# A change to a kernel

A Trainium2 kernel in raw Bass. Each change is traced through the code before it is run; then its result is given, and at the end why.

## The inputs

From the reference program:

~~~python
D_MODEL = 2048
BATCH = 1
SEQ = 256
DEPTH = 1
DEC_BATCH = 1
DEC_SEQ = 32
PAST_LEN = 128
CHUNK = 64
HEAD_DIM = 64
H_A = 12
KV_A = 4
H_IDX = 8
D_IDX = 64
TOPK_MAX = 256
H_B = 10
KV_B = 2
WINDOW = 128
B_PREV = WINDOW // CHUNK
H_C = 10
C_PREV = 8
C_REACH = C_PREV * CHUNK
C_MAX_REL = 256
D_MIX = (H_A + H_B + H_C) * HEAD_DIM
D_FF = 5504
N_BUCKETS = 32
T5_MAX_DIST = 1024
EPS = 1e-6
NEG = -1e30
ATTN_SCALE = HEAD_DIM ** -0.5
IDX_SCALE = (H_IDX * D_IDX) ** -0.5
SPLIT_WIDTHS = (H_A * HEAD_DIM, KV_A * HEAD_DIM, KV_A * HEAD_DIM, H_IDX * D_IDX, D_IDX, H_IDX,
                H_B * HEAD_DIM, KV_B * HEAD_DIM, KV_B * HEAD_DIM,
                H_C * HEAD_DIM, H_C * HEAD_DIM, H_C * HEAD_DIM)
D_IN = sum(SPLIT_WIDTHS)
kernel_name = 'hybrid_streaming_encoder_step'
_drawn_inputs = setup_inputs
def setup_inputs(seed: int = 0) -> dict:
    key = jax.random.key(seed)
    ks = jax.random.split(key, 20)
    nrm = lambda k, shape, s: jax.random.normal(k, shape, jnp.float32) * s
    n_b = min(WINDOW, PAST_LEN)
    n_c = min(C_REACH, PAST_LEN)
    return {
        'x_prompt': nrm(ks[0], (BATCH, SEQ, D_MODEL), 1.0),
        'x_sample': nrm(ks[1], (DEC_BATCH, DEC_SEQ, D_MODEL), 1.0),
        'cache_a_k': nrm(ks[2], (DEPTH, DEC_BATCH, PAST_LEN, KV_A, HEAD_DIM), 1.0),
        'cache_a_v': nrm(ks[3], (DEPTH, DEC_BATCH, PAST_LEN, KV_A, HEAD_DIM), 1.0),
        'cache_a_kidx': nrm(ks[4], (DEPTH, DEC_BATCH, PAST_LEN, D_IDX), 1.0),
        'cache_b_k': nrm(ks[5], (DEPTH, DEC_BATCH, n_b, KV_B, HEAD_DIM), 1.0),
        'cache_b_v': nrm(ks[6], (DEPTH, DEC_BATCH, n_b, KV_B, HEAD_DIM), 1.0),
        'cache_c_k': nrm(ks[7], (DEPTH, DEC_BATCH, n_c, H_C, HEAD_DIM), 1.0),
        'cache_c_v': nrm(ks[8], (DEPTH, DEC_BATCH, n_c, H_C, HEAD_DIM), 1.0),
        'w_in': nrm(ks[9], (DEPTH, D_MODEL, D_IN), D_MODEL ** -0.5),
        'w_out': nrm(ks[10], (DEPTH, D_MIX, D_MODEL), D_MIX ** -0.5),
        'qk_norm': 1.0 + nrm(ks[11], (DEPTH, 6, HEAD_DIM), 0.01),
        'sinks': nrm(ks[12], (DEPTH, H_B), 0.5),
        'c_rel_bias': nrm(ks[13], (DEPTH, 2 * C_MAX_REL + 1, H_C), 0.1),
        't5_rel_bias': nrm(ks[14], (N_BUCKETS, H_A + H_B), 0.1),
        'norm_gains': 1.0 + nrm(ks[15], (DEPTH, 3, D_MODEL), 0.01),
        'w_ffn_gate': nrm(ks[16], (DEPTH, 2, D_MODEL, D_FF), D_MODEL ** -0.5),
        'w_ffn_up': nrm(ks[17], (DEPTH, 2, D_MODEL, D_FF), D_MODEL ** -0.5),
        'w_ffn_down': nrm(ks[18], (DEPTH, 2, D_FF, D_MODEL), D_FF ** -0.5),
    }
def setup_inputs(seed=0):
    import zlib
    import numpy as np
    out = dict(_drawn_inputs(seed))
    spreads = {}
    factors = {'qk_norm': 5.254, 'sinks': 8.0, 'c_rel_bias': 7.729, 't5_rel_bias': 4.903}
    for name, (base, spread) in spreads.items():
        noise = np.random.default_rng([zlib.crc32(name.encode()), seed]).standard_normal(out[name].shape)
        drawn = base * np.exp(spread * noise) if base else spread * noise
        out[name] = __import__('jax').numpy.asarray(drawn.astype(out[name].dtype))
    for name, factor in factors.items():
        out[name] = (out[name] * factor).astype(out[name].dtype)
    return out
~~~

## The kernel

This version passes the check below. Parts that the changes do not touch are left out, as marked.

~~~python
from contextlib import ExitStack
import numpy as np
import concourse.bass as bass
from concourse import mybir
ALU = mybir.AluOpType
ACT = mybir.ActivationFunctionType
AX_X = mybir.AxisListType.X
F32 = mybir.dt.float32
F32R = mybir.dt.float32r
P = 128
HD = 64
CHUNK = 64
H_A, KV_A, H_IDX, H_B, KV_B, H_C = 12, 4, 8, 10, 2, 10
T5_BUCKETS, T5_MAX_DIST, C_MAX_REL = 32, 1024, 256
EPS = 1e-6
NEG = -1e30
# ... lines 17 to 19 left out
VEC = 3 * P
# ... lines 21 to 32 left out
        self.name, self.strips, self.tiles, self.n0, self.ld0 = name, strips, tiles, n0, ld0
        self.more = more
def plan_phases(d_tiles, f_tiles):
    phases, n, ld = [], 0, 0
# ... lines 37 to 42 left out
    for ffn in range(2):
# ... lines 44 to 57 left out
def encoder_step(nc, xp, xs, cak, cav, caki, cbk, cbv, cck, ccv, w_in, w_out, qk_norm, sinks, c_bias, t5_bias,
                 gains, w_gate, w_up, w_down, onehot,
                 yp, ys, pak, pav, paki, pbk, pbv, pck, pcv, sak, sav, saki, sbk, sbv, sck, scv):
    T_P, D = xp.shape[1:]
    T_S = xs.shape[1]
    PAST = cak.shape[2]
    D_IN = w_in.shape[2]
    D_FF = w_gate.shape[3]
    NT = T_P + T_S
    DT, FT = D // P, D_FF // P
# ... lines 68 to 70 left out
    phases = plan_phases(DT, FT)
# ... lines 72 to 86 left out
    with ctx:
        def sb(name, shape, dt=F32, scope=ctx):
            return scope.enter_context(nc.sbuf_tensor(name, shape, dt))
        def sem(name):
            return ctx.enter_context(nc.semaphore(name))
        xT = sb("xT", [P, DT, NT])
        h_hi = sb("h_hi", [P, DT, NT], F32R)
        h_lo = sb("h_lo", [P, DT, NT], F32R)
# ... lines 95 to 97 left out
        with ExitStack() as ffn_scope:
            gu_hi = sb("gu_hi", [P, thirds[0], NT], F32R, ffn_scope)
            gu_lo = sb("gu_lo", [P, thirds[0], NT], F32R, ffn_scope)
        o_hi = sb("o_hi", [P, 16, NT], F32R)
        o_lo = sb("o_lo", [P, 16, NT], F32R)
        ident = sb("ident", [P, P])
        mean_d = sb("mean_d", [P, P])
        mean_hd = sb("mean_hd", [P, P])
        mean_hd2 = sb("mean_hd2", [P, 2])
        eps = sb("eps", [P, 1])
        g_cols = sb("g_cols", [P, 3 * DT])
        qk_cols = sb("qk_cols", [P, 6])
        sink_rows = sb("sink_rows", [P, 2, 5])
        neg_sinks = sb("neg_sinks", [P, 2, 5])
        rstd = sb("rstd", [P, NT])
# ... lines 113 to 118 stand in the diff
        kt_i = sb("kt_i", [P, KEYS])
        kt_c = sb("kt_c", [P, KEYS])
        kc_cache = sb("kc_cache", [P, 5, P])
        v_a = sb("v_a", [P, 4, 2 * P])
        v_b = sb("v_b", [P, 4, P])
        with ExitStack() as scope:
            xrow = sb("xrow", [P, 3, D], F32, scope)
        with ExitStack() as scope:
            g_act = sb("g_act", [P, NT], F32, scope)
            g_sig = sb("g_sig", [P, NT], F32, scope)
            u_act = sb("u_act", [P, NT], F32, scope)
# ... lines 130 to 144 left out
        with ExitStack() as scope:
            flip = sb("flip", [P, P], F32, scope)
# ... lines 147 to 150 left out
            c_rows = sb("c_rows", [P, 3, H_C], F32, scope)
            cache_rows = sb("cache_rows", [P, 9, P], F32, scope)
            vec_t5 = sb("vec_t5", [H_A + H_B, VEC], F32, scope)
            vec_c = sb("vec_c", [H_C, VEC], F32, scope)
# ... lines 155 to 167 left out
        CACHE_TILES = [(cache_rows[:, 0, :], kt_a[:, 0, T_P:T_P + PAST]), (cache_rows[:, 1, :], kt_a[:, 1, T_P:T_P + PAST]),
                       (cache_rows[:, 2, :], kt_i[:, T_P:T_P + PAST]), (cache_rows[:, 3, :], kt_b[:, T_P:T_P + PAST])]
        CACHE_TILES += [(cache_rows[:, 4 + i, :], kc_cache[:, i, :]) for i in range(5)]
        psum = [ctx.enter_context(nc.psum_tensor(f"bank{b}", [P, 512], F32)) for b in range(8)]
        bank_w = psum[0:2]
# ... lines 173 to 175 left out
        bank_m = psum[7]
        vec_dram = nc.dram_tensor("bias_vectors", (H_A + H_B + H_C, VEC), F32, kind="Internal").ap()
# ... lines 178 to 181 left out
        used = sem("strip_multiplied")
        evac = sem("product_read")
# ... lines 184 to 186 left out
        gains_in = sem("gains_loaded")
        small_in = sem("small_inputs_loaded")
        cache_in = sem("cache_rows_loaded")
        vcache_in = sem("v_cache_loaded")
        pool_built = sem("pool_constants_cleared")
        consts = sem("constants_built")
# ... lines 193 to 199 stand in the diff
        hlo_rdy = sem("h_lo_ready")
        rstd_rdy = sem("x_rstd_ready")
        sig_rdy = sem("silu_ready")
        gu_rdy = sem("gated_ready")
        guh_rdy = sem("gated_hi_ready")
        gul_rdy = sem("gated_lo_ready")
        m_done = sem("misc_bank_written")
        m_free = sem("misc_bank_read")
# ... lines 208 to 237 left out
        iacc = sem("index_scores_summed")
        mask_rdy = sem("selection_ready")
        y_tr = sem("y_transposed")
        y_cp = sem("y_copied")
        y_out = [sem("y_stored0"), sem("y_stored1")]
        pe_passed = sem("narrow_product_begins")
# ... lines 244 to 249 stand in the diff
        KEY0 = [0, 0, T_P]
        CONSTS = 3
        def strip_no(ph, j, s):
            return j * 2 + (ph.n0 + s)
        def half_tiles(ph, half):
            return (slice(0, 8), slice(8, ph.tiles))[half ^ (ph.name == "wo")]
        def following(ph, j, s):
            if s == 0:
                return ph, j, 1
            if isinstance(j, int) and j == ph.strips // 2 - 1:
                return (ph.next, 0, 0) if ph.next else None
            return ph, j + 1, 0
        def bodies(eng, ph, body, peel_first=False, strips=2):
# ... lines 263 to 302 left out
        def norm_source(name):
            kt, z, g = {"ka0": (kt_a[:, 0, :], z_prep[:, 0, :], 1), "ka1": (kt_a[:, 1, :], z_prep[:, 1, :], 1),
                        "kb": (kt_b[:, :], z_prep[:, 8, :], 3), "kc": (kt_c[:, :], z_k[:, :], 5)}[name]
            return z, g, [(kt[:, 0:T_P], slice(0, T_P), slice(0, P)), (kt[:, T_P + PAST:KEYS], slice(T_P, NT), slice(0, P))]
        def scale_no(kind, b, p):
            return b + 1 if kind == "cb" else b * 2 + (p - 4)
        def set_squares(b, which):
# ... lines 310 to 315 stand in the diff
        def _(sp):
            sp.dma_start(xrow[0:T_S, 2, :], xs[0]).then_inc(xs_in, 16)
            def load_x(c):
                cols = slice(c * D // 4, (c + 1) * D // 4)
                sp.dma_start(xrow[:, 0:2, cols], xp[0, :, cols].rearrange("(t p) c -> p t c", p=P)).then_inc(x_in[c], 16)
            def pieces(ph, j, s):
                half = [slice(0, 8), slice(8, ph.tiles)]
                m = ph.more
                if ph.name == "up":
                    w = (w_gate if s == 0 else w_up)[0, m["ffn"]].rearrange("(k p) n -> p k n", p=P)
                    col = bass.ds(j * P + m["f0"] * P, P)
                    return [(raw[s][:, k, :], w[:, k, col]) for k in half]
                if ph.name == "down":
                    f0, f1 = m["f0"], m["f0"] + m["size"]
                    w = w_down[0, m["ffn"], f0 * P:f1 * P].rearrange("(k p) n -> p k n", p=P)
# ... lines 331 to 349 left out
            def load(ph, j, s, what=None):
# ... lines 351 to 353 left out
                for dst, src in what or pieces(ph, j, s):
                    sp.dma_start(dst, src).then_inc(ld[s], 16)
            for ph in phases:
                if ph.name in ("up", "down"):
                    first = 1 if ph.n0 == 0 else 0
# ... lines 359 to 416 left out
        def _(pe):
            def products(ph, j, s, rhs, ks, n, first_k, last_k, when=None):
                for k in ks:
# ... lines 420 to 425 left out
                    mm = pe.matmul(out, w_lo[s][:, k, :], hi, start=False, stop=(k == last_k))
                return mm
            def strip(ph, j, s, rhs, when=None, part=(0, None)):
                n = strip_no(ph, j, s)
                a, b = part[0], part[1] or ph.tiles
                if a == 0 and not (isinstance(n, int) and n < 2):
                    pe.wait_ge(evac, n - 1)
                if a < 8:
                    if a == 0:
                        pe.wait_ge(lo_rdy, n * 2 + 1)
                    mm = products(ph, j, s, rhs, range(a, min(b, 8)), n, 0, ph.tiles - 1, when)
                if b > 8:
                    if a <= 8:
                        pe.wait_ge(lo_rdy, n * 2 + 2)
                    mm = products(ph, j, s, rhs, range(max(a, 8), b), n, 0, ph.tiles - 1, when)
                if b == ph.tiles:
                    mm.then_inc(used, 1)
            def h_rhs(k):
                return h_hi[:, k, :], h_lo[:, k, :]
            def gu_rhs(k):
                return gu_hi[:, k, :], gu_lo[:, k, :]
            def o_rhs(k):
                return o_hi[:, k, :], o_lo[:, k, :]
            def misc_begin(m):
                if not (isinstance(m, int) and m == 0):
                    pe.wait_ge(m_free, m)
# ... lines 452 to 457 stand in the diff
                misc_begin(m)
                pe.matmul(bank_m[:, 0:NT], mean_hd[:, :], sq[:, :], start=True, stop=True).then_inc(m_done, 1)
            def set_sums(m, squares_done, keys, pairs):
                pe.wait_ge(set_sq, squares_done)
                misc_begin(m)
                if keys:
                    pe.matmul(bank_m[:, 0:NT], mean_hd[:, :], sq_set[0], start=True, stop=True)
                for p in pairs:
                    for r in range(3):
                        c = NT + scale_col(p, r)
                        mm = pe.matmul(bank_m[0:ROWS[r], c:c + 2], sq_set[1 + p][:, TOK[r]], mean_hd2[:, :], start=True, stop=True)
                mm.then_inc(m_done, 1)
            def turn_rows(m, tile, sample0):
                misc_begin(m)
                for t in range(2):
                    pe.transpose(bank_m[:, t * P:(t + 1) * P], tile[:, t * P:(t + 1) * P], ident[:, :])
                pe.transpose(bank_m[0:T_S, 2 * P:3 * P], tile[:, sample0:sample0 + T_S], ident[:, :]).then_inc(m_done, 1)
            def settled():
                pe.sem_inc(pe_passed, 1)
            def scores(U, r, b, q, kt):
# ... lines 478 to 481 left out
                for c in range(2):
                    half = slice(c * HD, (c + 1) * HD)
                    mm = pe.matmul(bank_s[c][0:ROWS[r], 0:NKEY[r]], q[half, TOK[r]],
                                   kt[half, KEY0[r]:KEY0[r] + NKEY[r]], start=True, stop=True)
                mm.then_inc(qk_done, 1)
            def turn_p(U, r, b):
# ... lines 488 to 493 left out
                for c in range(2):
                    if r < 2:
                        for kc in range(NKEY[r] // P):
                            o = (c * (NKEY[r] // P) + kc) * P
                            mm = pe.transpose(bank_t[b][:, o:o + P], s_buf[b][:, c, kc * P:(kc + 1) * P], ident[:, :])
                    else:
                        pe.transpose(bank_t[b][:, c * P:c * P + m], s_buf[b][0:m, c, 0:P], ident[0:m, 0:m])
                        mm = pe.transpose(bank_t[b][0:T_S, (2 + c) * P:(2 + c) * P + m], s_buf[b][0:m, c, P:P + T_S],
                                          ident[0:m, 0:m])
                mm.then_inc(t_done, 1)
            def out_v(U, r, b, pr, v):
# ... lines 505 to 508 left out
                cols = [slice(c * HD, (c + 1) * HD) for c in range(2)]
# ... lines 510 to 560 left out
            def prep_items(step):
                for it in PREP_ITEMS.get(step, []):
                    if it[0] == "n":
                        head_sum(misc_no[it], norm_no[it])
                    elif it[0] == "v":
                        tile, strips = {"va0": (2, 9), "va1": (3, 10), "vb": (9, 12)}[it[1]]
                        pe.wait_ge(evac, phase["prep"].n0 + strips)
# ... lines 568 to 575 left out
                    elif it[0] == "w":
                        misc_begin(misc_no[it])
                        pe.wait_ge(evac, phase["prep"].n0 + 6)
                        for t, (a, b) in enumerate(((0, P), (P, 2 * P), (2 * P, NT))):
                            mm = pe.transpose(bank_m[0:b - a, t * H_IDX:(t + 1) * H_IDX], zw[:, a:b], ident[0:H_IDX, 0:H_IDX])
                        mm.then_inc(m_done, 1)
                    elif it[0] == "i":
                        u = it[1]
                        r, t = idx_units[u]
                        pe.wait_ge(evac, phase["prep"].n0 + 5)
                        if u >= 2:
                            pe.wait_ge(irelu, u - 1)
                        for c in range(2):
                            half = slice(c * HD, (c + 1) * HD)
                            mm = pe.matmul(psum[2 + u % 2 * 2 + c][0:ROWS[r], 0:NKEY[r]],
                                           z_prep[half, 4 + t, TOK[r]], kt_i[half, KEY0[r]:KEY0[r] + NKEY[r]],
# ... lines 592 to 609 stand in the diff
                b = start_slot(TURNED)
                pe.transpose(b[:, 0:6], qk_rows[:, :], ident[0:6, 0:6]).then_inc(start_tr, 1)
                b = start_slot(TURNED + 1)
                pe.matmul(b[0:H_A + H_B, 0:VEC], t5_rows[:, :], hot[:, :], start=True, stop=True).then_inc(start_tr, 1)
# ... lines 614 to 632 stand in the diff
                    pe.wait_ge(y_cp, k - 1)
                for t in range(2):
                    pe.transpose(bank_t[s][:, t * P:(t + 1) * P], y_t[s][:, t * P:(t + 1) * P], ident[:, :])
                pe.transpose(bank_t[s][0:T_S, 2 * P:3 * P], y_t[s][:, T_P:NT], ident[:, :]).then_inc(y_tr, 1)
            def h_when(index):
                def when(k):
                    pe.wait_ge(hlo_rdy, DT * index + k + 1)
                return when
            gated = 0
            for ph in phases:
                if ph.name == "up":
                    if ph.more["first"]:
                        index = 2 * ph.more["ffn"]
# ... lines 646 to 658 stand in the diff
                elif ph.name == "down":
                    last = ph.tiles - 1
                    def gu_when(k, g=gated, last=last):
                        if k == 0:
                            pe.wait_ge(gul_rdy, g + last)
                        if k == last:
                            pe.wait_ge(gul_rdy, g + last + 1)
                    final = ph.next is None
                    def down_body(j, ph=ph, when=gu_when, final=final):
                        strip(ph, j, 0, gu_rhs, when)
                        if final and not (isinstance(j, int) and j == 0):
# ... lines 670 to 688 left out
                elif ph.name == "cb":
# ... lines 690 to 692 left out
                    def cb_body(i, ph=ph):
                        m = i * MISC_CB + (MISC_CB0 - MISC_CB)
                        pe.wait_ge(evac, i * 4 + ph.n0)
# ... lines 696 to 764 left out
        def _(act):
            act.dma_start(gain_rows[:, :], gains[0].rearrange("g (k p) -> (g k) p", p=P)).then_inc(gains_in, 16)
            def split(at, halves=(0, 1)):
                if at is None:
                    return
                ph, j, s = at
                n = strip_no(ph, j, s)
                if 0 in halves:
                    if ph.name == "wo":
                        act.wait_ge(ld_wo[s], j * (16 * WO_LOADS) + 16 * WO_LOADS)
                    else:
                        act.wait_ge(ld[s], j * 32 + (ph.ld0 * 32 + 32))
                    if halves == (0,) and ph.name == "wo" and j == 1:
                        act.wait_ge(part_used, 1)
                    elif not (isinstance(n, int) and n < 2):
                        act.wait_ge(used, n - 1)
                elif ph.name == "wo" and isinstance(j, int) and j == 1:
                    act.wait_ge(used, n - 1)
                for half in halves:
                    k = half_tiles(ph, half)
                    act.activation(w_hi[s][:, k, :], raw[s][:, k, :], ACT.Copy).then_inc(hi_rdy, 1)
            def h_tile(index, j):
                H = j + DT * index
                act.wait_ge(acc_rdy, H)
                act.activation(sqx[:, :], xT[:, j, :], ACT.Square).then_inc(sqx_rdy, 1)
                h_upper(index, j)
            def h_upper(index, j):
                act.activation(h_hi[:, j, :], xT[:, j, :], ACT.Copy, scale=g_cols[:, bass.ds(j + index * DT, 1)]).then_inc(hhi_rdy, 1)
            def x_norm(index):
                m = [0, 1, MISC_END][index]
                act.wait_ge(m_done, m + 1)
                if index:
                    act.wait_ge(rstd_rdy, index)
                act.activation(sd_x[:, :], bank_m[:, 0:NT], ACT.Sqrt, bias=eps[:, :]).then_inc(m_free, 1)
# ... lines 799 to 857 left out
            def prep_items(step):
                for it in PREP_ITEMS.get(step, []):
# ... lines 860 to 863 left out
                    elif it[0] == "v":
                        v, cols, _, _, _ = v_place(it[1])
# ... lines 866 to 870 left out
                    elif it[0] == "w":
                        act.wait_ge(m_done, misc_no[it] + 1)
                        act.activation(w_tok[:, 0:2, :], bank_m[:, 0:2 * H_IDX].rearrange("p (t c) -> p t c", t=2), ACT.Copy)
                        act.activation(w_tok[0:T_S, 2, :], bank_m[0:T_S, 2 * H_IDX:3 * H_IDX], ACT.Copy).then_inc(m_free, 1)
                    elif it[0] == "i":
                        u = it[1]
                        r, _ = idx_units[u]
# ... lines 878 to 884 left out
            def attention(body, kind, turn, split_half, tiles, sums):
                U = body * 6
                for k in range(8):
                    if k == 0 and kind == "cb":
                        act.wait_ge(v_out, body * 32 + VOUT_PREP * 32)
                        if not (isinstance(body, int) and body == 0):
                            act.wait_ge(pv_done, U)
                        place_v(turn, v_c, slice(0, P))
# ... lines 893 to 897 left out
                        out_hi(U, 0, tiles[0])
                    split_half(k + 1)
                    if k < 6:
                        exps(U, k, kind == "cb" and k >= 3, 1.0 if kind == "cb" else -1.0)
                    if k in sums:
# ... lines 903 to 916 stand in the diff
                    def body(j, ph=ph, F0=F0):
# ... lines 918 to 930 stand in the diff
                elif ph.name == "down" or ph.name == "wo":
                    index = 1 if ph.name == "down" else 2
                    h_after = ph.name == "wo" or (ph.more["last"] and ph.more["ffn"] == 0)
                    final = ph.next is None
                    def store_y(k, s):
                        act.wait_ge(y_tr, k + 1)
                        if not (isinstance(k, int) and k < 2):
                            act.wait_ge(y_out[s], (k - s) * 16)
                        act.activation(y_rows[:, s, 0:2, :], bank_t[s][:, 0:2 * P].rearrange("p (t c) -> p t c", t=2), ACT.Copy)
                        act.activation(y_rows[0:T_S, s, 2, :], bank_t[s][0:T_S, 2 * P:3 * P], ACT.Copy).then_inc(y_cp, 1)
# ... lines 941 to 943 left out
                        act.dma_start(ys[0][:, bass.ds(k * P, P)], y_rows[0:T_S, s, 2, :]).then_inc(y_out[s], 16)
                    def body(j, ph=ph, index=index, h_after=h_after, final=final):
                        for s in range(2):
# ... lines 947 to 959 left out
                            if h_after:
                                act.wait_ge(evac, strip_no(ph, j, s) + 1)
# ... lines 962 to 1005 left out
            for stored in y_out:
                act.wait_ge(stored, DT // 2 * 32)
        @block.vector
        def _(dve):
            steps = [0]
            def link(ins):
                steps[0] += 1
                ins.then_inc(dve_link, 1)
                dve.wait_ge(dve_link, steps[0])
            def split(at, halves=(0, 1)):
                if at is None:
                    return
                ph, j, s = at
                n = strip_no(ph, j, s)
                for half in halves:
                    k = half_tiles(ph, half)
# ... lines 1022 to 1033 stand in the diff
            def x_norm(index, n):
                m = [0, 1, MISC_END][index]
                dve.wait_ge(m_free, m + 1)
                if n:
                    dve.wait_ge(evac, n)
                dve.reciprocal(rstd[:, :], sd_x[:, :]).then_inc(rstd_rdy, 1)
                dve.wait_ge(rstd_rdy, index + 1)
            def read(n, s, dst, rows=slice(0, P), cols=slice(0, NT)):
                dve.wait_ge(used, n + 1)
                return dve.tensor_tensor(dst, bank_w[s][rows, cols], rstd[rows, cols], ALU.mult)
            def finish(name, m, q):
                z, gain, places = norm_source(name)
                dve.wait_ge(m_free, m + 1)
                if not (isinstance(q, int) and q == 0):
                    dve.wait_ge(qk_rdy, q)
                dve.reciprocal(rinv[:, :], sd[:, 0:NT]).then_inc(rinv_rdy, 1)
                dve.wait_ge(rinv_rdy, q + 1)
                for dst, cols, rows in places:
                    ins = dve.scalar_tensor_tensor(dst, z[rows, cols], qk_cols[rows, gain:gain + 1], rinv[rows, cols], ALU.mult, ALU.mult)
                ins.then_inc(qk_rdy, 1)
            def set_inverses(m, b, keys, pairs):
                dve.wait_ge(m_free, m + 1)
                c0, c1 = 4 * pairs[0], 4 * pairs[-1] + 4
                dve.reciprocal(q_scale[:, c0:c1], sd[:, NT + c0:NT + c1])
                c0, c1 = 8 + 2 * pairs[0], 8 + 2 * pairs[-1] + 2
                dve.reciprocal(q_scale[0:T_S, c0:c1], sd[0:T_S, NT + c0:NT + c1]).then_inc(scale_rdy, 1)
                if keys:
                    dve.reciprocal(rinv[:, :], sd[:, 0:NT]).then_inc(kinv_rdy, 1)
# ... lines 1062 to 1065 left out
                    for dst, cols, rows in places:
                        ins = dve.scalar_tensor_tensor(dst, z[rows, cols], qk_cols[rows, gain:gain + 1], rinv[rows, cols], ALU.mult, ALU.mult)
                    ins.then_inc(qk_rdy, 1)
            def smax(kind, body, u):
# ... lines 1070 to 1084 left out
                for c in range(2):
                    x = scale_col(p, r) + c
                    ins = dve.scalar_tensor_tensor(s_buf[b][0:m, c, 0:n], bank_s[c][0:m, 0:n], q_scale[0:m, x:x + 1],
# ... lines 1088 to 1142 left out
            def prep_items(step):
                for it in PREP_ITEMS.get(step, []):
# ... lines 1145 to 1148 left out
                    elif it[0] == "i":
# ... lines 1150 to 1153 left out
                        if u == 0:
                            dve.wait_ge(m_free, misc_no[("w",)] + 1)
                        for c in range(2):
                            w = w_tok[0:m, [1, 0, 2][r], 2 * t + c:2 * t + c + 1]
                            acc = idx_acc[r][0:m, :]
                            if t == 0 and c == 0:
                                ins = dve.tensor_scalar(acc, s_buf[u % 2][0:m, c, 0:n], w, None, ALU.mult)
                            else:
                                dve.wait_ge(iacc, 2 * u + c)
                                ins = dve.scalar_tensor_tensor(acc, s_buf[u % 2][0:m, c, 0:n], w, acc, ALU.mult, ALU.add)
                            ins.then_inc(iacc, 1)
                    elif it[0] == "t":
                        top_keys(*it[1:])
            def top_keys(r, first, last):
                m, n, rounds = ROWS[r], NKEY[r], (K_P if r < 2 else K_S) // 8
                acc = idx_acc[r][0:m, :]
                if first == 0:
                    dve.wait_ge(iacc, 8 * (r + 1))
                    link(dve.tensor_scalar(acc, acc, IDX_SCALE, None, ALU.mult))
                    if r < 2:
                        link(dve.memset(idx_acc[r][0:CHUNK, n - CHUNK:n], NEG))
                for _ in range(first, last):
                    link(dve.max(top8[0:m, :], acc))
# ... lines 1177 to 1210 stand in the diff
            for ph in phases:
                if ph.name == "up":
                    F0 = sum(p.more["size"] for p in phases[:phases.index(ph)] if p.name == "up")
                    def body(j, ph=ph, F0=F0):
# ... lines 1215 to 1230 stand in the diff
                            dve.wait_ge(gul_rdy, F)
                            dve.wait_ge(guh_rdy, F)
                        dve.tensor_tensor(gu[:, :], g_sig[:, :], u_act[:, :], ALU.mult).then_inc(gu_rdy, 1)
# ... lines 1234 to 1241 stand in the diff
                    factor = 0.5 if ph.name == "down" else 1.0
                    h_after = ph.name == "wo" or (ph.more["last"] and ph.more["ffn"] == 0)
                    done = 1 if ph.name == "down" and ph.more["ffn"] == 0 else 2 if ph.name == "wo" else 3
                    dve.wait_ge(hlo_rdy, DT * done)
                    if h_after:
                        dve.wait_ge(m_done, [0, 1, 2][index])
                        link(dve.memset(sumsq[:, :], 0.0))
                    final = ph.next is None
                    def body(j, ph=ph, index=index, factor=factor, h_after=h_after, final=final):
                        for s in range(2):
                            n = strip_no(ph, j, s)
                            tail = ph.name == "wo" and isinstance(j, int) and j == 0
# ... lines 1254 to 1257 left out
                            dve.wait_ge(used, n + 1)
                            dve.wait_ge(evac, n)
# ... lines 1260 to 1262 left out
                            dst = y_t[s][:, :] if final else xT[:, d, :]
                            dve.scalar_tensor_tensor(dst, bank_w[s][:, 0:NT], factor, xT[:, d, :], ALU.mult, ALU.add)\
                               .then_inc(evac, 1)
                            if tail and s == 0:
                                split((ph, 1, 0), (1,))
                            if h_after:
                                dve.wait_ge(evac, n + 1)
# ... lines 1270 to 1274 left out
                elif ph.name == "prep":
                    def body(j, ph=ph):
# ... lines 1277 to 1280 left out
                        read(n, 0, z_prep[:, 4 + j * 2, :]).then_inc(evac, 1)
                        split(following(ph, j, 1))
                        read(n + 1, 1, z_prep[:, 4 + j * 2 + 1, :]).then_inc(evac, 1)
# ... lines 1284 to 1299 left out
                elif ph.name == "cb":
# ... lines 1301 to 1306 left out
                    def body(i, ph=ph):
# ... lines 1308 to 1311 left out
                        def whole(t):
# ... lines 1313 to 1316 left out
                            else:
                                dve.wait_ge(m_done, m + 1)
                            read(n + t, t % 2, zs[t][:, :]).then_inc(evac, 1)
# ... lines 1320 to 1328 left out
                elif ph.name == "a":
                    dve.wait_ge(mask_rdy, 3)
                    def body(i, ph=ph):
# ... lines 1332 to 1334 left out
                        def whole(t):
                            dve.wait_ge(qn_rdy, i * 2 + (9 + t))
                            read(n + t, t, z_q[t][:, :]).then_inc(evac, 1)
# ... lines 1338 to 1347 left out
        def _(pool):
            pool.memset(ident[:, :], 0.0).then_inc(pool_built, 1)
            pool.wait_ge(pool_built, 1)
            pool.memset(flip[:, :], 0.0).then_inc(pool_built, 1)
            pool.wait_ge(pool_built, 2)
            pool.affine_select(out=ident[:, :], in_=ident[:, :], compare_op=ALU.not_equal, fill=1.0, base=0,
                               pattern=[[-1, P]], channel_multiplier=1).then_inc(consts, 1)
            pool.wait_ge(consts, 1)
            pool.affine_select(out=flip[:, :], in_=flip[:, :], compare_op=ALU.not_equal, fill=1.0, base=1 - P,
                               pattern=[[1, P]], channel_multiplier=1).then_inc(consts, 1)
# ... lines 1358 to 1371 stand in the diff
            def windows(first, step, count, apart):
                return bass.AP(vec_dram.tensor, first * VEC, [[step * VEC, count], [1, P], [apart * VEC, 2], [1, T_P]])
            win = {"c": windows(H_A + H_B, 2, 5, 1), "b": windows(H_A, 1, 5, 5),
                   "a0": windows(0, 1, 3, 3), "a1": windows(6, 1, 3, 3)}
            def load_bias(kind, at, p, body):
                if not (isinstance(body, int) and body == 0):
# ... lines 1378 to 1380 left out
                if kind in "bc":
                    pool.wait_ge(bias_ld[p], body * 16 + 16)
                    settled()
                    if kind == "b":
                        pool.memset(bias_rev[p][CHUNK:P, :, T_P - CHUNK:T_P], NEG).then_inc(window_msk, 1)
# ... lines 1386 to 1390 left out
            def place_c_cache(i):
                pool.tensor_copy(kt_c[:, T_P:T_P + PAST], kc_cache[:, i, :]).then_inc(kc_rdy, 1)
# ... lines 1393 to 1396 left out
            def place_q(b, p, n_done, number, gain):
# ... lines 1398 to 1402 left out
                pool.tensor_scalar(q_n[p][:, :], z[:, :], qk_cols[:, gain:gain + 1], ATTN_SCALE, ALU.mult, ALU.mult).then_inc(qn_rdy, 1)
                pool.wait_ge(qn_rdy, b * 2 + (p + 1))
                settled()
            def square(z, which, n_done, number):
                pool.wait_ge(evac, n_done)
                settled()
                pool.tensor_tensor(sq_set[which], z[:, :], z[:, :], ALU.mult).then_inc(set_sq, 1)
                pool.wait_ge(set_sq, number)
                settled()
            def store_v(m, v, cols, prompt, sample, first):
                pool.wait_ge(m_free, m + 1)
                settled()
                pool.dma_start(prompt.rearrange("(t p) c -> p t c", p=P), v[:, first:2, cols]).then_inc(v_out, 16)
                pool.dma_start(sample, v[0:T_S, 3, cols]).then_inc(v_out, 16)
# ... lines 1417 to 1422 left out
            def store_c(m, i):
                cols = bass.ds(i * P, P)
# ... lines 1425 to 1503 left out
~~~

## The check

Each version is built for the chip and then run in the instruction-level simulator with its race detector on. The run must end, and the outputs must be finite and agree with the reference within bounds. A version can fail by a data race, a semaphore race, a deadlock, NaN or inf, wrong values, a read of memory that it has not written, or a refusal by the build. The simulator fills memory that was never written with NaN and refuses most reads of bytes that still belong to an earlier tile.

## Change 1, to the kernel above

~~~diff
--- before.py
+++ after.py
@@ -113,6 +113,11 @@
         sumsq = sb("sumsq", [P, NT])
         sqx = sb("sqx", [P, NT])
         sd_x = sb("sd_x", [P, NT])
+        x_ssq = sb("x_ssq", [P, 3])
+        x_sd = sb("x_sd", [P, 3])
+        x_inv = sb("x_inv", [P, 3])
+        warm = gu_hi[:, 0:2, :].rearrange("p k n -> p (k n)")[:, 0:512]
+        x_square = gu_lo[:, 0:8, :].rearrange("p k n -> p (k n)")[:, 0:D]
         KEYS = T_P + PAST + T_S
         kt_a = sb("kt_a", [P, 2, KEYS])
         kt_b = sb("kt_b", [P, KEYS])
@@ -193,7 +198,11 @@
         start_tr = sem("start_transposed")
         start_cp = sem("start_copied")
         vec_out = sem("bias_vectors_stored")
-        x_sq = sem("first_x_squares_ready")
+        warm_rdy = sem("warm_tile_set")
+        x_cp_act = sem("x_copied_by_scalar")
+        x_sq = sem("first_x_squares_summed")
+        x_sd_rdy = sem("first_x_deviation_ready")
+        g_scaled = sem("first_gate_scaled")
         sqx_rdy = sem("x_squares_ready")
         acc_rdy = sem("x_squares_summed")
         hhi_rdy = sem("h_hi_ready")
@@ -244,6 +253,8 @@
         pool_passed = sem("pool_passed_wait")
         dve_link = sem("vector_step")
         block = ctx.enter_context(nc.Block())
+        bank_start = psum[2:7]
+        TURNED = 1 + DT
         TOK = [slice(P, 2 * P), slice(0, P), slice(T_P, NT)]
         ROWS = [P, P, T_S]
         NKEY = [T_P, P, PAST + T_S]
@@ -310,6 +321,8 @@
             return b * 3 + (which + 1)
         def a_squares(b, p):
             return b * 2 + (5 + p + 1)
+        def copied_by_act(k):
+            return k % 3 == 2
         def scale_col(p, r):
             return 4 * p + 2 * r if r < 2 else 8 + 2 * p
         @block.sync
@@ -452,6 +465,11 @@
             def x_norm(index):
                 pe.wait_ge(acc_rdy, DT * (index + 1))
                 misc_begin([0, 1, MISC_END][index])
+                if index == 0:
+                    for rows, cols in ((P, slice(0, P)), (P, slice(P, T_P)), (T_S, slice(T_P, NT))):
+                        mm = pe.matmul(bank_m[:, cols], mean_d[0:rows, :], sumsq[0:rows, cols], start=True, stop=True)
+                    mm.then_inc(m_done, 1)
+                    return
                 pe.matmul(bank_m[:, 0:NT], mean_d[:, :], sumsq[:, :], start=True, stop=True).then_inc(m_done, 1)
             def head_sum(m, q):
                 pe.wait_ge(sq_rdy, q + 1)
@@ -592,18 +610,25 @@
                                            start=True, stop=True)
                         mm.then_inc(iq_done, 1)
             phase = {p.name: p for p in phases if p.name not in ("up", "down")}
-            bank_start = psum[2:7]
-            TURNED = 1 + DT
             def start_slot(n):
-                if n >= len(bank_start):
-                    pe.wait_ge(start_cp, n - len(bank_start) + 1)
+                last = n - len(bank_start)
+                if last == 0:
+                    pe.wait_ge(start_cp, 1)
+                elif 0 < last < TURNED:
+                    pe.wait_ge(hlo_rdy, last)
+                    if copied_by_act(last - 1):
+                        pe.wait_ge(x_cp_act, (last - 1) // 3 + 1)
                 return bank_start[n % len(bank_start)]
-            def turn_x(k):
+            def turn_x(k, plain):
                 b = start_slot(1 + k)
                 if k % 4 == 0:
                     pe.wait_ge(x_in[k // 4], 16)
                 for t in range(2):
-                    pe.transpose(b[:, t * P:(t + 1) * P], xrow[:, t, k * P:(k + 1) * P], ident[:, :])
+                    src = xrow[:, t, k * P:(k + 1) * P]
+                    if plain:
+                        pe.matmul(b[:, t * P:(t + 1) * P], src, ident[:, :], start=True, stop=True)
+                    else:
+                        pe.transpose(b[:, t * P:(t + 1) * P], src, ident[:, :])
                 pe.transpose(b[:, T_P:NT], xrow[0:T_S, 2, k * P:(k + 1) * P], ident[0:T_S, 0:T_S]).then_inc(start_tr, 1)
             def turn_others():
                 pe.wait_ge(small_in, 16 * 6)
@@ -614,19 +639,24 @@
                 b = start_slot(TURNED + 2)
                 for blk in range(3):
                     c0 = (2 - blk) * P
-                    mm = pe.matmul(b[0:H_C, c0:c0 + P], c_rows[:, blk, :], flip[:, :], start=True, stop=True)
-                mm.then_inc(start_tr, 1)
+                    pe.matmul(b[0:H_C, c0:c0 + P], c_rows[:, blk, :], flip[:, :], start=True, stop=True)
                 pe.wait_ge(cache_in, 16 * 5)
-                for i, (src, _) in enumerate(CACHE_TILES):
-                    b = start_slot(TURNED + 3 + i)
-                    pe.transpose(b[:, 0:P], src, ident[:, :]).then_inc(start_tr, 1)
+                pe.transpose(b[:, 3 * P:4 * P], CACHE_TILES[8][0], ident[:, :]).then_inc(start_tr, 1)
+                for half in range(2):
+                    b = start_slot(TURNED + 3 + half)
+                    for i in range(4):
+                        mm = pe.transpose(b[:, i * P:(i + 1) * P], CACHE_TILES[4 * half + i][0], ident[:, :])
+                    mm.then_inc(start_tr, 1)
+            pe.wait_ge(warm_rdy, 1)
+            for _ in range(9):
+                pe.matmul(bank_m[:, :], warm[:, 0:P], warm, start=True, stop=True)
             pe.wait_ge(consts, CONSTS)
             pe.wait_ge(gains_in, 16)
             pe.transpose(start_slot(0)[:, 0:3 * DT], gain_rows[:, :], ident[0:3 * DT, 0:3 * DT]).then_inc(start_tr, 1)
-            AHEAD = 11
+            AHEAD = 8
             pe.wait_ge(xs_in, 16)
             for k in range(AHEAD):
-                turn_x(k)
+                turn_x(k, True)
             def turn_y(ph, k, s):
                 pe.wait_ge(evac, k + (ph.n0 + 1))
                 if not (isinstance(k, int) and k < 2):
@@ -646,13 +676,15 @@
                         begin = ph.n0 == 0
                         def when(k, index=index, begin=begin):
                             if begin and k + AHEAD < DT:
-                                turn_x(k + AHEAD)
+                                turn_x(k + AHEAD, False)
                             h_when(index)(k)
                         strip(ph, 0, 0, h_rhs, when)
-                        x_norm(index)
+                        if not begin:
+                            x_norm(index)
                         strip(ph, 0, 1, h_rhs)
                         if begin:
                             turn_others()
+                            x_norm(index)
                     with pe.Fori(1 if ph.more["first"] else 0, ph.strips // 2) as j:
                         strip(ph, j, 0, h_rhs)
                         strip(ph, j, 1, h_rhs)
@@ -903,14 +935,22 @@
                         set_deviation(*sums[k])
                 out_hi(U, 1, tiles[1])
             phase = {p.name: p for p in phases if p.name not in ("up", "down")}
-            for j in range(DT):
-                act.wait_ge(start_cp, 2 + j)
-                h_upper(0, j)
-                if j >= 2:
-                    act.wait_ge(acc_rdy, j - 1)
-                act.activation((sqx, sd_x)[j % 2][:, :], xT[:, j, :], ACT.Square).then_inc(x_sq, 1)
-                if j == 6:
-                    split((phases[0], 0, 0))
+            act.wait_ge(start_cp, 1)
+            for k in range(DT):
+                act.wait_ge(start_tr, 2 + k)
+                tile = bank_start[(1 + k) % len(bank_start)][:, 0:NT]
+                act.activation(h_hi[:, k, :], tile, ACT.Copy, scale=g_cols[:, k:k + 1]).then_inc(hhi_rdy, 1)
+                if copied_by_act(k):
+                    act.activation(xT[:, k, :], tile, ACT.Copy).then_inc(x_cp_act, 1)
+                if k in (5, 9):
+                    split((phases[0], 0, 0), (k // 9,))
+            def x_squares(t):
+                rows = (P, P, T_S)[t]
+                act.activation(x_square[0:rows, :], xrow[0:rows, t, :], ACT.Square, accum_out=x_ssq[0:rows, t:t + 1]).then_inc(x_sq, 1)
+            def x_deviation():
+                act.wait_ge(x_sq, 3)
+                act.activation(x_sd[:, 0:2], x_ssq[:, 0:2], ACT.Sqrt, bias=eps[:, :], scale=1.0 / D)
+                act.activation(x_sd[0:T_S, 2:3], x_ssq[0:T_S, 2:3], ACT.Sqrt, bias=eps[0:T_S, :], scale=1.0 / D).then_inc(x_sd_rdy, 1)
             for ph in phases:
                 if ph.name == "up":
                     F0 = sum(p.more["size"] for p in phases[:phases.index(ph)] if p.name == "up")
@@ -918,13 +958,22 @@
                         F = j + F0
                         n = strip_no(ph, j, 0)
                         split(following(ph, j, 0))
-                        if ph.more["first"] and isinstance(j, int) and j == 0:
+                        begin = isinstance(n, int) and n == 0
+                        if begin:
+                            x_squares(0)
+                            x_squares(1)
+                            split(following(ph, j, 1))
+                            x_squares(2)
+                            x_deviation()
+                            act.wait_ge(g_scaled, 1)
+                        elif ph.more["first"] and isinstance(j, int) and j == 0:
                             x_norm(2 * ph.more["ffn"])
                         act.wait_ge(evac, n + 1)
                         if not (isinstance(F, int) and F == 0):
                             act.wait_ge(gu_rdy, F)
                         act.activation(g_sig[:, :], g_act[:, :], ACT.Silu).then_inc(sig_rdy, 1)
-                        split(following(ph, j, 1))
+                        if not begin:
+                            split(following(ph, j, 1))
                         act.wait_ge(gu_rdy, F + 1)
                         act.activation(gu_hi[:, j, :], gu[:, :], ACT.Copy).then_inc(guh_rdy, 1)
                     bodies(act, ph, body, peel_first=ph.more["first"])
@@ -1022,12 +1071,11 @@
                     dve.wait_ge(hi_rdy, n * 2 + (half + 1))
                     dve.tensor_tensor(w_lo[s][:, k, :], raw[s][:, k, :], w_hi[s][:, k, :].bitcast(F32), ALU.subtract)\
                        .then_inc(lo_rdy, 1)
-            def h_tile(index, j, own_sum=True):
+            def h_tile(index, j):
                 H = j + DT * index
-                if own_sum:
-                    dve.wait_ge(sqx_rdy, H + (1 - DT))
-                    dve.wait_ge(acc_rdy, H)
-                    dve.tensor_tensor(sumsq[:, :], sumsq[:, :], sqx[:, :], ALU.add).then_inc(acc_rdy, 1)
+                dve.wait_ge(sqx_rdy, H + (1 - DT))
+                dve.wait_ge(acc_rdy, H)
+                dve.tensor_tensor(sumsq[:, :], sumsq[:, :], sqx[:, :], ALU.add).then_inc(acc_rdy, 1)
                 dve.wait_ge(hhi_rdy, H + 1)
                 dve.scalar_tensor_tensor(h_lo[:, j, :], xT[:, j, :], g_cols[:, bass.ds(j + index * DT, 1)],
                                          h_hi[:, j, :].bitcast(F32), ALU.mult, ALU.subtract).then_inc(hlo_rdy, 1)
@@ -1177,34 +1225,62 @@
                     link(dve.match_replace(acc, top8[0:m, :], acc, TAKEN))
                 if last == rounds:
                     dve.tensor_scalar(a_mask[r][0:m, :], acc, TAKEN / 2, NEG, ALU.is_gt, ALU.mult).then_inc(mask_rdy, 1)
-            for tile, value in ((sumsq[:, :], 0.0), (mean_d[:, :], 1.0 / D), (eps[:, :], EPS), (mean_hd[:, :], 0.0),
+            dve.memset(warm.bitcast(F32), 1.0).then_inc(warm_rdy, 1)
+            for tile, value in ((mean_d[:, :], 1.0 / D), (eps[:, :], EPS), (mean_hd[:, :], 0.0),
                                 (mean_hd[0:HD, 0:HD], 1.0 / HD), (mean_hd2[:, :], 0.0), (mean_hd2[0:HD, 0:1], 1.0 / HD),
                                 (mean_hd2[HD:P, 1:2], 1.0 / HD)):
                 link(dve.memset(tile, value))
             dve.wait_ge(consts, 2)
             dve.memset(mean_hd[HD:P, HD:P], 1.0 / HD).then_inc(consts, 1)
-            bank_start = psum[2:7]
-            def start_copy(n, dst, src_cols, rows=slice(0, P), last=True):
-                dve.wait_ge(start_tr, n + 1)
-                ins = dve.tensor_copy(dst, bank_start[n % 5][rows, src_cols])
+            def start_copy(turned, dst, src_cols, rows=slice(0, P), last=True):
+                dve.wait_ge(start_tr, turned + 1)
+                ins = dve.tensor_copy(dst, bank_start[turned % len(bank_start)][rows, src_cols])
                 if last:
                     ins.then_inc(start_cp, 1)
             start_copy(0, g_cols[:, :], slice(0, 3 * DT))
-            start_copy(1, xT[:, 0, :], slice(0, NT))
-            for j in range(DT):
-                if j + 1 < DT:
-                    start_copy(2 + j, xT[:, j + 1, :], slice(0, NT))
-                dve.wait_ge(start_cp, 2 + j)
-                h_tile(0, j, own_sum=False)
-                if j == 6:
-                    split((phases[0], 0, 0))
+            dve.wait_ge(start_cp, 1)
+            for k in range(DT):
+                dve.wait_ge(start_tr, 2 + k)
+                tile = bank_start[(1 + k) % len(bank_start)][:, 0:NT]
+                if not copied_by_act(k):
+                    dve.tensor_copy(xT[:, k, :], tile)
+                dve.wait_ge(hhi_rdy, k + 1)
+                dve.scalar_tensor_tensor(h_lo[:, k, :], tile, g_cols[:, k:k + 1], h_hi[:, k, :].bitcast(F32),
+                                         ALU.mult, ALU.subtract).then_inc(hlo_rdy, 1)
+                if k in (5, 9):
+                    split((phases[0], 0, 0), (k // 9,))
+            def x_inverse():
+                dve.wait_ge(x_sd_rdy, 1)
+                dve.reciprocal(x_inv[:, 0:2], x_sd[:, 0:2])
+                link(dve.reciprocal(x_inv[0:T_S, 2:3], x_sd[0:T_S, 2:3]))
+                for t, (rows, cols) in enumerate(((P, slice(0, P)), (P, slice(P, T_P)), (T_S, slice(T_P, NT)))):
+                    ins = dve.tensor_scalar(sumsq[0:rows, cols], ident[0:rows, 0:rows], x_inv[0:rows, t:t + 1], None, ALU.mult)
+                ins.then_inc(acc_rdy, DT)
+            def first_pair():
+                split((phases[0], 0, 1))
+                dve.wait_ge(used, 1)
+                dve.tensor_copy(g_act[:, :], bank_w[0][:, 0:NT]).then_inc(evac, 1)
+                split((phases[0], 1, 0))
+                x_inverse()
+                dve.wait_ge(used, 2)
+                dve.tensor_copy(u_act[:, :], bank_w[1][:, 0:NT]).then_inc(evac, 1)
+                place_others()
+                dve.wait_ge(m_done, 1)
+                dve.tensor_scalar(rstd[:, :], bank_m[:, 0:NT], float(D), None, ALU.mult).then_inc(m_free, 1)
+                dve.wait_ge(m_free, 1)
+                dve.wait_ge(evac, 2)
+                dve.tensor_tensor(g_act[:, :], g_act[:, :], rstd[:, :], ALU.mult).then_inc(g_scaled, 1)
+                dve.tensor_tensor(u_act[:, :], u_act[:, :], rstd[:, :], ALU.mult).then_inc(rstd_rdy, 1)
+                dve.wait_ge(rstd_rdy, 1)
             def place_others():
-                n = 1 + DT
+                n = TURNED
                 start_copy(n, qk_cols[:, :], slice(0, 6))
                 start_copy(n + 1, vec_t5[:, :], slice(0, VEC), slice(0, H_A + H_B))
-                start_copy(n + 2, vec_c[:, :], slice(0, VEC), slice(0, H_C))
-                for i, (_, dst) in enumerate(CACHE_TILES):
-                    start_copy(n + 3 + i, dst, slice(0, P))
+                start_copy(n + 2, vec_c[:, :], slice(0, VEC), slice(0, H_C), last=False)
+                start_copy(n + 2, kc_cache[:, 4, :], slice(3 * P, 4 * P))
+                for i in range(4):
+                    start_copy(n + 3, CACHE_TILES[i][1], slice(i * P, (i + 1) * P), last=i == 3)
+                start_copy(n + 4, kc_cache[:, 0:4, :].rearrange("p t c -> p (t c)"), slice(0, 4 * P))
                 dve.wait_ge(small_in, 16 * 6)
                 link(dve.tensor_scalar(neg_sinks[:, :, :].rearrange("p a b -> p (a b)"), sink_rows[:, :, :].rearrange("p a b -> p (a b)"),
                                        -1.0, None, ALU.mult))
@@ -1215,16 +1291,19 @@
                         F = j + F0
                         n = strip_no(ph, j, 0)
                         later = not (isinstance(F, int) and F == 0)
-                        split(following(ph, j, 0))
-                        if ph.more["first"] and isinstance(j, int) and j == 0:
-                            x_norm(2 * ph.more["ffn"], ph.n0)
-                        if later:
-                            dve.wait_ge(sig_rdy, F)
-                        read(n, 0, g_act[:, :]).then_inc(evac, 1)
-                        split(following(ph, j, 1))
-                        if later:
-                            dve.wait_ge(gu_rdy, F)
-                        read(n + 1, 1, u_act[:, :]).then_inc(evac, 1)
+                        if isinstance(n, int) and n == 0:
+                            first_pair()
+                        else:
+                            split(following(ph, j, 0))
+                            if ph.more["first"] and isinstance(j, int) and j == 0:
+                                x_norm(2 * ph.more["ffn"], ph.n0)
+                            if later:
+                                dve.wait_ge(sig_rdy, F)
+                            read(n, 0, g_act[:, :]).then_inc(evac, 1)
+                            split(following(ph, j, 1))
+                            if later:
+                                dve.wait_ge(gu_rdy, F)
+                            read(n + 1, 1, u_act[:, :]).then_inc(evac, 1)
                         dve.wait_ge(evac, n + 2)
                         dve.wait_ge(sig_rdy, F + 1)
                         if later:
@@ -1234,8 +1313,6 @@
                         dve.wait_ge(gu_rdy, F + 1)
                         dve.wait_ge(guh_rdy, F + 1)
                         dve.tensor_tensor(gu_lo[:, j, :], gu[:, :], gu_hi[:, j, :].bitcast(F32), ALU.subtract).then_inc(gul_rdy, 1)
-                        if isinstance(n, int) and n == 0:
-                            place_others()
                     bodies(dve, ph, body, peel_first=ph.more["first"])
                 elif ph.name in ("down", "wo"):
                     index = 1 if ph.name == "down" else 2
@@ -1358,14 +1435,10 @@
             pool.wait_ge(consts, 2)
             def settled():
                 pool.sem_inc(pool_passed, 1)
-            for j in range(DT):
-                pool.wait_ge(x_sq, j + 1)
-                if j:
-                    pool.wait_ge(acc_rdy, j)
-                pool.tensor_tensor(sumsq[:, :], sumsq[:, :], (sqx, sd_x)[j % 2][:, :], ALU.add).then_inc(acc_rdy, 1)
+            pool.wait_ge(hlo_rdy, DT)
             for src, dst in ((cbk, sbk), (cbv, sbv), (cck, sck), (ccv, scv)):
                 pool.dma_start(dst[0, 0, 0:P - T_S], src[0, 0, T_S:P]).then_inc(misc_out, 16)
-            pool.wait_ge(start_cp, 1 + DT + 3)
+            pool.wait_ge(start_cp, 1 + 3)
             pool.dma_start(vec_dram[0:H_A + H_B, :], vec_t5[:, :]).then_inc(vec_out, 16)
             pool.dma_start(vec_dram[H_A + H_B:H_A + H_B + H_C, :], vec_c[:, :]).then_inc(vec_out, 16)
             pool.wait_ge(vec_out, 32)
~~~

### Trace

1. Hunks in order.
   - Allocations add `x_ssq`, `x_sd`, `x_inv`, with `warm` a view of `gu_hi` and `x_square` a view of `gu_lo`.
   - Semaphores `warm_rdy`, `x_cp_act`, `x_sd_rdy`, `g_scaled` appear; `x_sq` changes meaning.
   - `bank_start = psum[2:7]` and `TURNED = 17` are hoisted; `copied_by_act` is added.
   - PE `x_norm(0)` becomes three matmuls over diagonal blocks. `start_slot` waits on `hlo_rdy` and `x_cp_act`. `turn_x` gets a plain matmul form, `turn_others` packs the cache tiles, nine warm matmuls go to `bank_m`, and AHEAD is 8.
   - The first `strip` pair moves `x_norm` after `turn_others`.
   - ACT reads the transposed x from PSUM, and squares rows of `xrow` in the first gate/up body.
   - DVE loses `own_sum`, reads PSUM for `h_lo`, and gains `x_inverse` and `first_pair`.
   - Pool drops the square sums and waits on `hlo_rdy`, then on `start_cp` 4.

2. Sizes of the views. NT = 288. `warm` takes 2 × 288 = 576 columns and keeps 512, one bank of fp32. `x_square` takes 8 × 288 = 2304 and keeps 2048. FT is 43, so if `thirds[0]` is the largest of three parts it is at least 15 and both slices fit; the line that sets it is left out. `gu_hi[:, 0, :]` is first written by ACT after `gu_rdy`, which follows `used`, which follows the warm matmuls. `gu_lo[:, 0, :]` is written after `guh_rdy`, later on ACT than `x_squares`. Both views are quiet by then.

3. `start_slot` counts. Slots 0 to 4 need nothing. n = 5 waits `start_cp` 1. n = 6 reuses the bank of x tile 0 and waits `hlo_rdy` 1; n = 8 reuses tile 2 and waits `hlo_rdy` 3 and `x_cp_act` 1. The last, n = 21, reuses the bank of tile 15: `hlo_rdy` 16, and 15 % 3 is 0, so ACT owes no copy. DVE's own `xT` copy precedes its `hlo_rdy` increment in a strict FIFO. The banks are not overwritten early.

4. Do the counts let the start finish? PE turns 8 tiles, then tile k+8 inside the first strip before `hlo_rdy` k+1. For k = 7 it turns tile 15 as slot 16 (`hlo_rdy` 11)! That looks higher than the 8 tiles h-processed so far, but DVE and ACT need only `start_tr` 2+k, and tiles 0 to 14 are already turned, so `hlo_rdy` 11 is reachable. At k = 0, slot 9 needs `hlo_rdy` 4, also reachable with 8 tiles turned. The splits at k = 5 and 9 wait only for loads and `hi_rdy`. No cycle.

5. Do the first pair's waits close? ACT: split (0,1), squares 0 and 1, split (1,0) after `used` 1, square 2, deviation, then `g_scaled`. DVE: split (0,1), `used` 1, g copy, split (1,0), `x_sd_rdy`, `acc_rdy` +16, `used` 2, `place_others`, `m_done` 1. PE: strip 0, strip 1, `turn_others`, `x_norm` at `acc_rdy` 16. Nothing waits backwards. `start_cp` becomes 1, 2, 3, 4 by `vec_c`, packed with `kc_cache[:, 4]`, so the Pool's 4 is right. `m_free` gets its one increment from DVE.

6. Arithmetic of `x_norm(0)`. Column j of a block holds 1/sd at row j, and `mean_d` is 1/D, so every partition gets inv_j / D, and `float(D)` restores it. The sample block uses 32 rows and 32 columns. `sumsq` off those blocks is not read, and later phases memset it. Values hold.

7. PSUM readers at the start. ACT does `act.wait_ge(start_tr, 2 + k)` and then `act.activation(h_hi[:, k, :], tile, ...)`. DVE does `dve.wait_ge(start_tr, 2 + k)` and then `dve.tensor_copy(xT[:, k, :], tile)` for k = 0, 1, 3, ... with no wait between the two engines. For k = 0 both read bank psum[3], partitions 0 to 127, released by the same increment. For k = 2 ACT's `xT` copy and DVE's `h_lo` instruction both read one bank after `hhi_rdy` 3. The Trainium skill's PSUM page says that ScalarE and VectorE reads of one bank × quadrant at once raise `PSUM_COLLISION`, reads against reads included. Before this change DVE alone copied these banks. That is a conflict nothing orders; whether this detector counts read pairs is not shown.

8. Who else holds the bytes of `xrow`? It is allocated in `with ExitStack() as scope: xrow = sb("xrow", [P, 3, D], ...)`, which closes; the next scope begins with `g_act`. The released space starts where `xrow` started, so `g_act` takes `xrow[:, 0, 0:288]`, `g_sig` columns 288 to 575 and `u_act` 576 to 863. No earlier hole is seen: `o_hi` and `o_lo` (36,864 bytes) were placed over the released `gu` pair. Formerly the printed readers of `xrow` were PE's turns, all inside strip 0, so DVE's `used` 1 ordered them before `g_act`.

9. Now ACT reads it too: `act.activation(x_square[0:rows, :], xrow[0:rows, t, :], ACT.Square, ...)` with t = 0 covers columns 0 to 2047. DVE writes `dve.tensor_copy(g_act[:, :], bank_w[0][:, 0:NT])` after `split((phases[0], 0, 1))` and `used` 1. Does either wait include the square? The split needs `hi_rdy` 3 and 4, incremented by ACT's `split(following(ph, j, 0))`, which stands before `x_squares(0)`. `used` 1 needs `lo_rdy` 1 and 2, and `hlo_rdy` 16, all from earlier ACT work. The first `x_sq` wait is `act.wait_ge(x_sq, 3)`, and its result reaches DVE only in `x_inverse`, after the g copy. So ACT's read of row 0 and DVE's write of `g_act` are unordered.

10. Does the same hit the others? The `u_act` write follows `x_inverse`, hence `x_sd_rdy` 1 and all three squares. `g_sig` is written by ACT itself, after its wait for `x_sq` 3. Only `g_act` is exposed.

11. Remaining places. `accum_out` targets are fresh columns and `x_sq` 3 guards their read. `x_inv` is written on partitions 0 to 31 for column 2 and read there after a `link`, whose completion also follows the earlier reciprocal on the in-order engine. The `memset` through `warm.bitcast(F32)` feeds an F32R matmul; the Trainium skill does not say whether a builder wants a rounded producer. Lines 130 to 144 and 147 to 150 are left out, but cannot move `g_act` ahead in its own scope.

12. Weighing. Counts, values and space lead to no failure. Two unordered pairs remain: the double PSUM read at k = 0, met first if it is counted, and the ACT read of `xrow[:, 0, 0:288]` against the DVE write of `g_act`, a read-write race on SBUF bytes. Both belong to one class. The forecast is that the race detector stops this version; the smaller risk is a build refusal of the warm operand.

Verdict before the run: it fails with a data race (chance of passing: 17 in 100).

### Result

The version failed with a data race.

~~~text
PsumBankConflict: PSUM bank conflict (core 0): Activation READ(bank3) and the earlier DVE READ(bank3) both use PSUM bank 3, partitions 0-31, and nothing orders them: the earlier instruction is DVE instruction #11 and engine Activation is only synchronized with DVE instructions through #10.
Prior Instruction I-6865 : DVE TensorCopy wait:S[start_transposed]>=2 out=[dt.float32@xT_set:[[4608, 128], [1, 288]]] in=[dt.float32@bank3_set:[[512, 128], [1, 288]]] 
Current Instruction I-5234 : ACT Activation wait:S[start_transposed]>=2 out=[dt.float32r@h_hi_set:[[4608, 128], [1, 288]]] in=[dt.float32@bank3_set:[[512, 128], [1, 288]], 0, dt.float32@g_cols_set:[[48, 128], [1, 1]], 0] func=ActivationFunctionType.Copy  update:S[h_hi_ready]++1
~~~

## Trying a fix

Step 7 found it: bank3 is `psum[3]`, I-6865 is DVE's `xT` copy (DVE #11), I-5234 ACT's `h_hi` read, both released by `start_transposed` 2. DVE must read after `hhi_rdy`, and after `x_cp_act` on ACT-copied tiles. Step 9's `g_act` race needs `x_sq` 1.

~~~diff
--- before.py
+++ after.py
@@ -1243,7 +1243,9 @@
                 dve.wait_ge(start_tr, 2 + k)
                 tile = bank_start[(1 + k) % len(bank_start)][:, 0:NT]
-                if not copied_by_act(k):
+                dve.wait_ge(hhi_rdy, k + 1)
+                if copied_by_act(k):
+                    dve.wait_ge(x_cp_act, k // 3 + 1)
+                else:
                     dve.tensor_copy(xT[:, k, :], tile)
-                dve.wait_ge(hhi_rdy, k + 1)
                 dve.scalar_tensor_tensor(h_lo[:, k, :], tile, g_cols[:, k:k + 1], h_hi[:, k, :].bitcast(F32),
                                          ALU.mult, ALU.subtract).then_inc(hlo_rdy, 1)
@@ -1260,4 +1262,5 @@
                 split((phases[0], 0, 1))
                 dve.wait_ge(used, 1)
+                dve.wait_ge(x_sq, 1)
                 dve.tensor_copy(g_act[:, :], bank_w[0][:, 0:NT]).then_inc(evac, 1)
                 split((phases[0], 1, 0))
~~~

Every ACT read of a start bank now precedes DVE's reads of it, and `hlo_rdy` still orders PE's reuse. ACT reaches each awaited increment without needing that DVE step, so no cycle arises; for k = 2 the count is 1. `x_sq` 1 comes before ACT's wait for `used`. The risks left are a hidden overlap through left-out allocations and the three unwaited writes of `x_square`. A pass is more likely than not. Chance of passing: 77 in 100.

The patched version failed with a data race.

~~~text
RaceCondition: Single-core race (core 0)
WRITE(gu_lo) without proper synchronization with prior op WRITE(gu_lo) which is Activation instruction #27, but this WRITE is only synchronized with Activation instructions through #17.
Prior Instruction I-5276 : ACT Activation out=[dt.float32r@gu_lo_set:[[4320, 128], [1, 2048]], dt.float32@x_ssq_set:[[3, 128], [1, 1]]] in=[dt.float32@xrow_set:[[6144, 128], [1, 2048]], 0, 1, 0] func=ActivationFunctionType.Square  update:S[first_x_squares_summed]++1
Current Instruction I-5277 : ACT Activation out=[dt.float32r@gu_lo_set:[[4320, 128], [1, 2048]], dt.float32@x_ssq_set+1:[[3, 128], [1, 1]]] in=[dt.float32@xrow_set+2048:[[6144, 128], [1, 2048]], 0, 1, 0] func=ActivationFunctionType.Square  update:S[first_x_squares_summed]++1
~~~

### A second try, on top of the first

The bank3 fault is gone, and a fault it hid now shows in lines of the change that the first patch left alone. `x_squares` writes its elementwise result into the one view `x_square` of `gu_lo` on every call. I-5276 is ACT #27, t = 0; I-5277 is t = 1, with source offset 2048 and sum column 1. Both write gu_lo columns 0 to 2047, the calls are adjacent, and ACT is synchronized with itself only through #17. Issue order alone does not satisfy the detector; a wait or an explicit drain must show that the earlier write has completed. The third call repeats the overlap. Each square already increments `x_sq`, so call t has to wait for count t. Placing that wait inside `x_squares` covers both pairs; separate scratch views would take more space for results that nothing reads.

~~~diff
--- before.py
+++ after.py
@@ -947,4 +947,6 @@
             def x_squares(t):
                 rows = (P, P, T_S)[t]
+                if t:
+                    act.wait_ge(x_sq, t)
                 act.activation(x_square[0:rows, :], xrow[0:rows, t, :], ACT.Square, accum_out=x_ssq[0:rows, t:t + 1]).then_inc(x_sq, 1)
             def x_deviation():
~~~

Before call 1 the count is 1 and before call 2 it is 2, each from ACT's own earlier increments, so the waits cannot block forever and order all three writes. `x_deviation` still sees 3, and DVE's wait for 1 counts only the first square. The nine warm writes of `bank_m` got past the detector already. What remains is a later fault hidden behind this one, in `first_pair` or through left-out allocations; a pass is likely. Chance of passing: 82 in 100.

The patched version passed the check.

The run confirms that both reported faults are gone: DVE reads each tile's bank after ACT, and each square follows the one before. The patched version was not run on a chip. The patch cures both and gives up the overlap of ACT's `h_hi` read with DVE's `xT` copy. PE's `x_cp_act` wait in `start_slot` is now redundant. `dve.wait_ge(x_sq, 1)` was not tested alone, and no run reported the `g_act` race it answers.

## Why change 1 failed

The deciding rule is in the message and in the Trainium skill's PSUM page: two engines may not use one bank and quadrant at once, and a read against a read counts. The former kernel was protected because DVE alone read these banks and ACT worked from `xT` after `start_cp`.

The second fault has its own rule: two writes of the same SBUF bytes by one engine still need a wait, directly or through another engine, or an explicit drain, that shows the first complete. The nine warm matmuls write one PSUM bank with no wait between them and passed, so the rule is not for every pair of writes by TensorE. Before the change `gu_lo` had no such scratch use.

A chip could be harmed by the first fault: the PSUM page measured ScalarE and VectorE reads colliding, with status 1004 and mostly wrong data. Whether these two reads would overlap in time was not run on a chip. For the second, nothing reads `x_square` and the sums go to separate columns, so no wrong output is shown. The waits inside `x_squares` change no value that is read; they give the check the order that it asks for.

The trace in hindsight. Step 7 decided the first run, naming the k = 0 pair, psum[3] and the shared increment. Its doubt "whether this detector counts read pairs is not shown" is settled: it does.

Step 12's "Two unordered pairs remain" missed the fault of the second run. Step 11 looked at the fresh `accum_out` columns and at the wait for `x_sq` 3, but not at the shared elementwise output `x_square`.

Step 8 has one false phrase, that PE's turns of `xrow` were "all inside strip 0". With `AHEAD = 11`, tiles 0 to 10 were turned before strip 0 and only 11 to 15 inside it. The order before `used` 1 still holds.

The `g_act` race over `xrow` in steps 8 to 10 was not reported. It is likely, and the patched version orders that pair with `x_sq` 1.

Step 4 has a false count, "the 8 tiles h-processed so far". Before slot 16 the PE has already waited for `hlo_rdy` 10 at slot 15, so at least 10 tiles are processed; that 11 is reachable still holds.

Step 2 rested on the left-out `thirds`. The second message gives `gu_lo` a row of 4320 elements, 15 × 288, which bears out the size it assumed. Step 11's doubt about a refused warm operand is settled, since simulation began.

To carry over. When a second engine starts reading a PSUM tile directly, check that one reader waits for the other, not only for the matmul that filled it. Two reads of one bank and quadrant by two engines conflict when only the same increment releases both and nothing orders one after the other. Check scratch outputs too: repeated writes of one SBUF view by one engine need something between them that shows the earlier write complete, even if nothing reads the result.
